# A change to a kernel

A Trainium2 kernel in raw Bass. Each change is traced through the code before it is run; then its result is given, and at the end why.

## The inputs

From the reference program:

~~~python
D_MODEL = 1024
BATCH = 1
SEQ = 512
DEPTH = 1
S5_GROUPS = 16
S5_GROUP_DIM = 16
S5_WIDTH = S5_GROUPS * S5_GROUP_DIM
S5_STATE = 64
S5_DT_MIN = 1e-3
S5_DT_MAX = 1e-1
MLSTM_HEADS = 4
MLSTM_HEAD_DIM = 96
MLSTM_WIDTH = MLSTM_HEADS * MLSTM_HEAD_DIM
MLSTM_CHUNK = 128
CONV_WIDTH = 4
FOX_HEADS = 6
FOX_HEAD_DIM = 64
FOX_WIDTH = FOX_HEADS * FOX_HEAD_DIM
FOX_BLOCK = 128
N_BRANCHES = 3
FFN_HIDDEN = -(-8 * D_MODEL // (3 * 256)) * 256
EPS = 1e-6
IN_SIZES = (S5_WIDTH,
            MLSTM_WIDTH,
            MLSTM_WIDTH,
            MLSTM_WIDTH,
            MLSTM_HEADS,
            MLSTM_HEADS,
            FOX_WIDTH,
            FOX_WIDTH,
            FOX_WIDTH,
            FOX_HEADS,
            N_BRANCHES * D_MODEL)
N_IN = S5_WIDTH + 3 * MLSTM_WIDTH + 2 * MLSTM_HEADS + 3 * FOX_WIDTH + FOX_HEADS + N_BRANCHES * D_MODEL
kernel_name = 'hybrid_s5_mlstm_fox_adaln'
~~~

The reference program's inputs, by name, type and shape:

~~~text
x: float32 [1, 512, 1024]
c: float32 [1, 1024]
mod_w: float32 [1, 1024, 6144]
mod_b: float32 [1, 6144]
norm1_g: float32 [1, 1024]
norm2_g: float32 [1, 1024]
w_in: float32 [1, 1024, 5646]
b_in: float32 [1, 5646]
s5_a_re: float32 [1, 16, 64]
s5_a_im: float32 [1, 16, 64]
s5_log_dt: float32 [1, 16]
s5_b_re: float32 [1, 16, 64, 16]
s5_b_im: float32 [1, 16, 64, 16]
s5_c_re: float32 [1, 16, 16, 64]
s5_c_im: float32 [1, 16, 16, 64]
s5_d: float32 [1, 256]
s5_w_glu: float32 [1, 256, 256]
mlstm_conv_w: float32 [1, 4, 384]
mlstm_conv_b: float32 [1, 384]
mlstm_wq: float32 [1, 4, 96, 96]
mlstm_wk: float32 [1, 4, 96, 96]
mlstm_norm_g: float32 [1, 384]
w_up_s5: float32 [1, 256, 1024]
w_up_mlstm: float32 [1, 384, 1024]
w_up_fox: float32 [1, 384, 1024]
w_out: float32 [1, 1024, 1024]
ffn_w1: float32 [1, 1024, 2816]
ffn_w3: float32 [1, 1024, 2816]
ffn_w2: float32 [1, 2816, 1024]
final_g: float32 [1024]
~~~

## The kernel

This version passes the check below. Parts that the changes do not touch are left out, as marked.

~~~python
import math
from contextlib import ExitStack
import concourse.bass as bass
from concourse import mybir
F32 = mybir.dt.float32
F32R = mybir.dt.float32r
I32 = mybir.dt.int32
ALU = mybir.AluOpType
ACT = mybir.ActivationFunctionType
AX = mybir.AxisListType
P = 128
D = 1024
KB = D // P
L = 512
NT = L // P
FF = 2816
NF = FF // P
# ... lines 18 to 48 left out
S_UP = NA
S_OUT = S_UP + KB
S_F1 = S_OUT + KB
# ... lines 52 to 58 left out
def build(nc, x, c, mod_w, mod_b, norm1_g, norm2_g, w_in, b_in, a_re, a_im, log_dt, b_re, b_im,
# ... lines 60 to 62 left out
    with es:
        base = (nc.sbuf_base + 127) // 128 * 128
        KiB = 1024
        def at(name, shape, dt, kib):
            return nc.alloc_sbuf_tensor_at(name, shape, dt, offset=base + int(kib * KiB))
        def sem(name):
            return es.enter_context(nc.semaphore(name))
# ... lines 70 to 77 left out
        ident = sm("ident", [P])
        negmask = sm("negmask", [P])
        ones = sm("ones", [P])
        vec = sm("vec", [P])
        s5c = sm("s5c", [P])
        modc = sm("modc", [48])
        gs1 = sm("gs1", [KB])
        gs2 = sm("gs2", [KB])
# ... lines 86 to 95 left out
        rstd = sm("rstd", [NT])
# ... lines 97 to 111 left out
        h_hi = at("h_hi", [P, KB, L], F32R, 7)
        h_lo = at("h_lo", [P, KB, L], F32R, 23)
# ... lines 114 to 117 left out
        raw = at("raw", [P, 4, KB, P], F32, 39)
        wlo = at("wlo", [P, 4, KB, P], F32R, 39)
# ... lines 120 to 194 left out
        XT = Z + 12.125
        xtok2 = at("xtok2", [P, NT, D], F32, XT)
        xT = at("xT", [P, KB, L], F32, XT + 16)
        mt = [at("mt0", [P, 3, L], F32, 115), at("mt1", [P, 3, L], F32, X)]
        sq = at("sq", [P, 2, L], F32, 115)
        sqa = at("sqa", [P, L], F32, 121)
        htmp = at("htmp", [P, 4, L], F32, 123)
        htm2 = at("htm2", [P, 4, L], F32, 131)
        whi4 = at("whi4", [P, 4, KB, P], F32R, 55)
        a_hi = at("a_hi", [P, NF, L], F32R, 71)
        a_lo = at("a_lo", [P, NF, L], F32R, 71 + 44)
        sil = at("sil", [P, 2, L], F32, 159)
        aa = at("aa", [P, 2, L], F32, 163)
        sq2 = at("sq2", [P, 2, L], F32, 159)
# ... lines 209 to 214 stand in the diff
        s_const = sem("constants_ready")
        s_zero = sem("zeroed_for_dma")
        s_rows = sem("rows2_loaded")
        s_rows1 = sem("rows1_loaded")
        s_ldt = sem("log_dt_repeated")
        s_x = [sem(f"x_loaded{i}") for i in range(NT)]
        s_mod0 = [sem(f"mod_first_loaded{i}") for i in range(KB)]
        s_small = sem("small_weights_loaded")
        s_s5w = sem("s5_weights_loaded")
        w_loaded = [sem(f"w_loaded{i}") for i in range(4)]
        w_hi = sem("w_hi_ready")
        w_lo = sem("w_lo_ready")
        w_mm = sem("w_chunk_multiplied")
# ... lines 228 to 241 left out
        s_mcol = sem("mod_group_columns")
        s_late = sem("late_mod_columns_ready")
        s_modc = sem("mod_columns_ready")
        s_ssq = sem("x_square_sums")
        s_std = sem("std_ready")
        s_xn = sem("x_normalised")
        s_xt = sem("x_transposed")
        s_xnc = sem("x_transposed_copied")
        s_hhi = sem("h_hi_ready")
        s_hs = sem("h_in_float32")
# ... lines 252 to 257 stand in the diff
        s_tab = sem("s5_tables")
        s_bpad = sem("s5_b_placed")
        s_bt = sem("s5_b_transposed")
        s_btc = sem("s5_b_copied")
        s_ct = sem("s5_c_transposed")
        s_ctc = sem("s5_c_powers_ready")
        s_u4 = sem("s5_u_by_chunk_position")
        s_vin = sem("s5_chunk_inputs")
        s_rot = sem("s5_inputs_rotated")
        s_scan = sem("s5_scans")
# ... lines 268 to 317 left out
        s_x2t = sem("x_retransposed")
        s_x2c = sem("x_retransposed_copied")
        s_up = sem("w_up_gated")
# ... lines 321 to 323 left out
        s_col = sem("columns_out")
        s_sq = sem("squares_ready")
        s_sqa = sem("squares_accumulated")
        s_sqmm = sem("squares_summed")
        s_rr = sem("rstd2_ready")
        s_gs2 = sem("scale2_ready")
        s_x1g = sem("x1_scaled")
        s_rb = sem("rstd_broadcast")
        s_h2 = sem("x1_over_rms")
        s_act = sem("act_products")
# ... lines 334 to 336 left out
        s_sil = sem("silu_ready")
        s_ahi = sem("act_hi_ready")
        s_alo = sem("act_lo_ready")
# ... lines 340 to 360 left out
        SLOT_LOADS = {}
        count = [0, 0, 0, 0]
        for s in range(S_F1):
            count[s % 4] += 16 * (3 if s == S_F or S_UP <= s < S_OUT else 1)
# ... lines 365 to 389 left out
        def _(sp_):
# ... lines 391 to 402 left out
            for s in range(3):
                sp_.dma_start(raw[:, s], win_cols(*A_CHUNKS[s])).then_inc(w_loaded[s], 16)
# ... lines 405 to 414 left out
            sp_.dma_start(raw[:, 3], win_cols(*A_CHUNKS[3])).then_inc(w_loaded[3], 16)
# ... lines 416 to 419 left out
            for s in range(4, NA):
                sp_.wait_ge(w_mm, s - 3)
                if s == S_F:
                    for c0, n, at0 in ((OFF_MF, MH, 0), (OFF_FF, FH, MH), (OFF_MI, MH, 32)):
                        sp_.dma_start(raw[:, s % 4, :, at0:at0 + n],
                                      w_in[:, c0:c0 + n].rearrange("(k p) n -> p k n", p=P)
                                      ).then_inc(w_loaded[s % 4], 16)
                else:
                    sp_.dma_start(raw[:, s % 4], win_cols(*A_CHUNKS[s])).then_inc(w_loaded[s % 4], 16)
# ... lines 429 to 450 left out
            for e in range(2 * KB):
                s = S_UP + e
                sp_.wait_ge(w_mm, s - 3)
                if e < KB:
                    for w, k0, k1 in ((w_up_s5, 0, 2), (w_up_m, 2, 5), (w_up_f, 5, 8)):
                        sp_.dma_start(raw[:, s % 4, k0:k1, :],
                                      w[:, e * P:(e + 1) * P].rearrange("(k p) n -> p k n", p=P)
                                      ).then_inc(w_loaded[s % 4], 16)
                else:
                    n = e - KB
                    sp_.dma_start(raw[:, s % 4], w_out[:, n * P:(n + 1) * P].rearrange("(k p) n -> p k n", p=P)
                                  ).then_inc(w_loaded[s % 4], 16)
# ... lines 463 to 465 left out
            sp_.dma_start(gfin[:], final_g.rearrange("(a n) -> a n", a=1).broadcast_to([P, D])).then_inc(s_gf, 16)
            with sp_.Fori(0, NF // 2) as i:
                for u in range(4):
                    s = S_F1 + u
                    sp_.wait_ge(w_mm, s - 3 + i * 4)
                    w = (w1, w3)[u % 2]
                    sp_.dma_start(raw[:, s % 4],
                                  w[:, bass.ds(i * (2 * P) + (u // 2) * P, P)].rearrange("(k p) n -> p k n", p=P)
                                  ).then_inc(w_loaded[s % 4], 16)
            with sp_.Fori(0, 2) as i:
                for u in range(12):
                    s = S_F2 + u
                    n, piece = divmod(u, 3)
                    sp_.wait_ge(w_mm, s - 3 + i * 12)
                    r0, nk = 8 * piece * P, W2K[piece]
                    sp_.dma_start(raw[:, s % 4, 0:nk, :],
                                  w2[r0:r0 + nk * P, bass.ds(i * (4 * P) + n * P, P)].rearrange("(k p) n -> p k n", p=P)
                                  ).then_inc(w_loaded[s % 4], 16)
# ... lines 484 to 489 left out
        def _(pool):
            steps = [0]
            nc.gpsimd.memset(ident[:], 0.0).then_inc(s_const, 1)
            nc.gpsimd.memset(negmask[:], 0.0).then_inc(s_const, 1)
            nc.gpsimd.memset(ones[:], 1.0).then_inc(s_const, 1)
# ... lines 495 to 505 left out
            def link(ins):
                steps[0] += 1
                ins.then_inc(pool_step, 1)
                pool.wait_ge(pool_step, steps[0])
# ... lines 510 to 550 left out
            for e in range(2, 18):
                n = e - 11
                if n >= 1:
                    pool.wait_ge(s_sq, n + 1)
                    if n == 1:
                        T(sqa[:], sq[:, 0], sq[:, 1], ALU.add).then_inc(s_sqa, 1)
                    else:
                        pool.wait_ge(s_sqa, n - 1)
                        T(sqa[:], sqa[:], sq[:, n % 2], ALU.add).then_inc(s_sqa, 1)
            for k in H2_POOL:
                pool.wait_ge(s_hf, k + 1)
                T(h_lo[:, k], htm2[:, k % 4], h_hi[:, k].bitcast(F32), ALU.subtract).then_inc(s_hlop, 1)
            pool.wait_ge(s_alo, NF)
            for n in range(1, KB - 1):
                pool.wait_ge(s_sq, KB + n + 1)
                if n == 1:
                    T(sqa2[:], sq2[:, 0], sq2[:, 1], ALU.add).then_inc(s_sqa, 1)
                else:
                    pool.wait_ge(s_sqa, KB - 3 + n)
                    T(sqa2[:], sqa2[:], sq2[:, n % 2], ALU.add).then_inc(s_sqa, 1)
        @block.scalar
        def _(act):
            steps = [0]
            def link(ins):
                steps[0] += 1
                ins.then_inc(act_step, 1)
                act.wait_ge(act_step, steps[0])
# ... lines 578 to 587 left out
            A(cf[:], s5c[:, 96:104], ACT.Silu).then_inc(s_cf, 1)
# ... lines 589 to 594 left out
            A(rstd[:], ssq[:], ACT.Sqrt, bias=epst[:, 0:1], scale=1.0 / D).then_inc(s_std, 1)
            act.wait_ge(s_scal, 1)
            A(sp[:, SN], sp[:, TH], ACT.Sin).then_inc(s_trig, 1)
            A(sp[:, SH], sp[:, TH], ACT.Sin, scale=0.5).then_inc(s_trig, 1)
            def tables():
                act.wait_ge(s_ang, NS5)
                A(tab_s[:], tab_c[:], ACT.Sin, scale=TURN).then_inc(s_tab, 1)
                link(A(tab_c[:], tab_c[:], ACT.Abs))
                A(tab_c[:], tab_c[:], ACT.Sin, bias=halfpi[:, 0:1], scale=-TURN).then_inc(s_tab, 1)
            def hi(s):
                act.wait_ge(w_loaded[s % 4], SLOT_LOADS[s])
                if s >= 4:
                    act.wait_ge(w_mm, s - 2)
                if s == S_F:
                    A(w_high(s)[:, :, 0:10], raw[:, s % 4, :, 0:10], ACT.Copy)
                    A(w_high(s)[:, :, 32:36], raw[:, s % 4, :, 32:36], ACT.Copy).then_inc(w_hi, 1)
                else:
                    A(w_high(s), raw[:, s % 4], ACT.Copy).then_inc(w_hi, 1)
            def evac(s):
                kind, i = A_CHUNKS[s]
                src = ps[s % 2]
                act.wait_ge(w_mm, s + 1)
                if kind == "f":
                    act.wait_ge(s_small, 16 * 15)
                    A(fz[:], src[0:36, :], ACT.Identity, bias=fbias[0:36, 0:1]).then_inc(s_evac, 1)
# ... lines 620 to 622 left out
                if kind == "u":
                    A(uj[:, i], src[:].rearrange("p (c j) -> p j c", j=4), ACT.Identity, bias=b).then_inc(s_evac, 1)
                elif kind in ("mqk", "fk"):
                    dst = {"mqk": mqk, "fk": kf}[kind]
                    A(dst[:, i], src[:], ACT.Identity, bias=b).then_inc(s_evac, 1)
                elif kind in ("mv", "fv"):
# ... lines 629 to 631 left out
                    A(vtmp[:, v % 2], src[:], ACT.Identity, bias=b).then_inc(s_evac, 1)
                elif kind == "mo":
                    act.wait_ge(s_halfb, 4)
                    A(mo[:, i], src[:], ACT.Tanh, bias=hb[:, 24 + i:25 + i], scale=0.5).then_inc(s_evac, 1)
                elif kind == "fq":
                    A(qf[:, i], src[:], ACT.Identity, bias=bq8[:, i:i + 1], scale=FD ** -0.5).then_inc(s_evac, 1)
                else:
# ... lines 639 to 646 left out
                    A(gates[:, i], src[:], ACT.Tanh, bias=hb[:, i:i + 1], scale=0.5).then_inc(s_evac, 1)
            def v_copy(v):
                act.wait_ge(s_vt, v + 1)
                src = ps[6][:].rearrange("p (t n) -> p t n", n=P)
                if v >= 3:
                    A(vf[:, :, (v - 3) * P:(v - 2) * P], src, ACT.Copy).then_inc(s_vc, 1)
# ... lines 653 to 656 left out
                for c0, c1 in zip(cuts, cuts[1:]):
                    h, d0 = divmod(c0, MD)
                    ins = A(vm[:, :, h, d0:d0 + c1 - c0], src[:, :, c0 - v * P:c1 - v * P], ACT.Copy)
                ins.then_inc(s_vc, 1)
            def fox_copy(n):
# ... lines 662 to 665 left out
                A(pt[:, n % 2, 0:P * (t + 1)], ps[5][:, 0:P * (t + 1)], ACT.Copy).then_inc(s_fc, 1)
            def fox_exp(n):
# ... lines 668 to 674 left out
                A(pf[:, n % 3, 0:ln], ps[3 + n % 2][:, 0:ln], ACT.Exp, bias=nmx[:, n % 2:n % 2 + 1],
                  accum_out=rsum[:, n:n + 1]).then_inc(s_fe, 1)
            def fox_hi(t):
                act.wait_ge(s_foc, t + 1)
                A(yf_hi[:, :, t * P:(t + 1) * P], fox[:, :, t * P:(t + 1) * P], ACT.Copy).then_inc(s_yhi, 1)
            def row_copy(n):
                act.wait_ge(s_mrow, n + 1)
                ln = PE_COLS[n][1] - PE_COLS[n][0]
                A(modrow[:, n, 0:ln], ps[4 + n][0:1, 0:ln], ACT.Copy).then_inc(s_mrowc, 1)
            for k in range(KB):
                act.wait_ge(s_xt, k + 1)
                A(xnT[:, k], ps[k % 4][:], ACT.Copy).then_inc(s_xnc, 1)
            row_copy(0)
            row_copy(1)
            hi(0)
            hi(1)
            for k in range(KB):
                act.wait_ge(s_modc, 2 + 2 * (k // 4))
                b, g = modc[:, k:k + 1], gs1[:, k:k + 1]
                if k % 2:
                    if k >= 3:
                        act.wait_ge(s_hlo, k - 1)
                    A(hs[:, 1], xnT[:, k], ACT.Identity, bias=b, scale=g).then_inc(s_hs, 1)
# ... lines 698 to 703 stand in the diff
                if 3 <= t < NA + 3:
                    evac(t - 3)
                if 11 <= t < 17:
                    v_copy(t - 11)
                if t == 7:
                    tables()
                if t == B_AT + 3:
                    act.wait_ge(s_bt, 4)
                    for g in range(4):
                        q, ut = divmod(g, 2)
                        A(bT[:, q, 4 * ut:4 * ut + 4, :].rearrange("p a b -> p (a b)"), ps[BT_BANK[g]][:],
                          ACT.Copy).then_inc(s_btc, 1)
                    blocks = bpad[:].rearrange("n q i j g p -> n (q i) j (g p)")
                    A(blocks[:, :, 0:3], blocks[:, :, 3:4].broadcast_to([P, 16, 3, 32]), ACT.Copy).then_inc(s_brep, 1)
                for ut in range(2):
                    if t == KM_AT[ut] + 3:
# ... lines 720 to 722 left out
                        for j in range(4):
                            ins = A(hkr[32 * j:32 * j + 32, 4 * ut:4 * ut + 4, 32 * j:P],
                                    lag[32 * j:32 * j + 32, :, 0:P - 32 * j], ACT.Copy)
                        ins.then_inc(s_kc, 1)
                if t == 16:
                    link(A(lf[:], fz[0:10, :], ACT.Abs))
                    link(A(lf[:], lf[:], ACT.Exp, scale=-1.0))
                    A(lf[:], lf[:], ACT.Ln, bias=1.0).then_inc(s_ln, 1)
# ... lines 731 to 733 left out
                if t in (10, 12, 14):
# ... lines 735 to 738 left out
                    A(ctmp[:], cx[:, ci], ACT.Tanh, scale=0.5).then_inc(s_convt, 1)
# ... lines 740 to 744 left out
                for h in range(MH):
                    a = MQK_AT[h]
                    if t == a + 3:
# ... lines 748 to 752 left out
                        A(qr[:, h % 2, :], ps[2][0:MD, :], ACT.Copy, scale=0.5).then_inc(s_mqkc, 1)
                        A(kr[:, h % 2, :], ps[5][0:MD, :], ACT.Copy, scale=0.5 * MD ** -0.5).then_inc(s_mqkc, 1)
# ... lines 755 to 759 left out
                for i in range(2):
                    if t == 33 + 2 * i:
                        act.wait_ge(s_glu, i + 1)
                        act.wait_ge(s_ymm, 2)
                        A(pb[:, i], ps[(2, 7)[i]][:], ACT.Tanh, scale=0.5).then_inc(s_glut, 1)
                if t == 36:
                    act.wait_ge(s_mvar, 1)
                    A(mrms[:], mrms[:], ACT.Sqrt, bias=epst[:, 0:1], scale=1.0 / MD).then_inc(s_mstd, 1)
                if t == 38:
                    act.wait_ge(s_y5, 2)
                    act.wait_ge(s_ms, NT * MH)
                    for i in range(2):
                        A(ys_hi[:, i].rearrange("p (c j) -> p j c", j=4), y5[:, i], ACT.Copy,
                          scale=0.5).then_inc(s_yhi, 1)
                if t == 42:
                    act.wait_ge(s_hm, 3)
                    for i in range(3):
                        A(ym_hi[:, i], hm[:, i], ACT.Identity, scale=ngh[:, i:i + 1]).then_inc(s_yhi, 1)
# ... lines 778 to 793 left out
                if 0 <= n < KB:
                    act.wait_ge(s_x2t, n + 1)
                    A(xT[:, n], ps[6][:], ACT.Copy).then_inc(s_x2c, 1)
                n = t - S_UP - 3
                if 0 <= n < KB:
                    for m in ([n - 1] if n else []) + ([n] if n == KB - 1 else []):
                        act.wait_ge(s_sum, 2 * (m + 1))
                        A(m_hi[:, m], mt[m % 2][:, 0], ACT.Copy, scale=0.5).then_inc(s_mhi, 1)
                n = t - S_OUT - 3
                if 0 <= n < KB:
                    act.wait_ge(s_col, n + 1)
# ... lines 805 to 848 stand in the diff
                        s = S_F1 + 4 + 2 * u + w
                        act.wait_ge(w_loaded[s % 4], SLOT_LOADS[s] + i * 16)
                        act.wait_ge(w_mm, i * 4 + (s - 3))
                        A(whi4[:, s % 4], raw[:, s % 4], ACT.Copy).then_inc(w_hi, 1)
            def hi_w2(q):
                s = S_F2 + q
                nk = W2K[q % 3]
                act.wait_ge(w_loaded[s % 4], SLOT_LOADS[s])
                act.wait_ge(w_mm, s - 3)
                A(whi4[:, s % 4, 0:nk], raw[:, s % 4, 0:nk], ACT.Copy).then_inc(w_hi, 1)
            def square2(n):
                act.wait_ge(s_col, KB + n + 1)
                if n >= 2:
                    act.wait_ge(s_sqa, KB - 2 + max(1, n - 2))
                A(sq2[:, n % 2], xT[:, n], ACT.Square).then_inc(s_sq, 1)
            for n in (NF - 2, NF - 1):
                u = n % 2
                act.wait_ge(w_mm, n * 2 + S_F1 + 1)
                A(sil[:, u], ps[2 * u][:], ACT.Silu).then_inc(s_sil, 1)
                act.wait_ge(s_act, n + 3)
                A(a_hi[:, n], aa[:, u], ACT.Copy).then_inc(s_ahi, 1)
# ... lines 870 to 879 left out
            act.wait_ge(s_sqmm, 2)
            A(rstd[:], ps[6][:, 8:8 + NT], ACT.Sqrt, bias=epst[:, 0:1], scale=1.0 / D).then_inc(s_std, 1)
            for t in range(NT):
                act.wait_ge(s_std, 4)
                act.wait_ge(s_og, t + 1)
                A(otok[:, t, 0:512], otok[:, t, 0:512], ACT.Copy, scale=rstd[:, t:t + 1]).then_inc(s_oa, 1)
        @block.vector
        def _(dve):
            V = nc.vector
            steps = [0]
            def link(ins):
                steps[0] += 1
                ins.then_inc(dve_step, 1)
                dve.wait_ge(dve_step, steps[0])
# ... lines 894 to 902 left out
            V.memset(warm2[:], 0.0).then_inc(s_act, 2)
# ... lines 904 to 929 left out
            def exact_exp(o, src):
# ... lines 931 to 933 left out
                ts(c_(KQ), c_(KQ), MAGIC, None, ALU.subtract)
# ... lines 935 to 948 left out
            ts(c_(KQ), c_(KQ), MAGIC, None, ALU.subtract)
# ... lines 950 to 1010 left out
            def c_masked():
                dve.wait_ge(s_ct, 1)
                dve.wait_ge(s_bpad, 4)
                for q in range(2):
                    V.tensor_tensor(dall[:, q, :, 0, :], ps[5][:, 256 * q:256 * q + 256].rearrange("n (i p) -> n i p", p=32),
                                    bmask[:, q].unsqueeze(1).broadcast_to([P, NS5, 32]), ALU.mult).then_inc(s_ctc, 1)
# ... lines 1017 to 1020 left out
            for k in range(KB):
                if k == 1:
                    dve.wait_ge(s_std, 1)
                    link(V.reciprocal(rstd[:], rstd[:]))
                    for t in range(NT):
                        V.tensor_scalar(xtok[:, t], xtok[:, t], rstd[:, t:t + 1], None, ALU.mult).then_inc(s_xn, 1)
# ... lines 1027 to 1040 left out
            def lo(s):
                dve.wait_ge(w_hi, s + 1)
                if s == S_F:
                    V.tensor_tensor(wlo[:, s % 4, :, 0:10], raw[:, s % 4, :, 0:10],
                                    w_high(s)[:, :, 0:10].bitcast(F32), ALU.subtract)
                    V.tensor_tensor(wlo[:, s % 4, :, 32:36], raw[:, s % 4, :, 32:36],
                                    w_high(s)[:, :, 32:36].bitcast(F32), ALU.subtract).then_inc(w_lo, 1)
                else:
                    V.tensor_tensor(wlo[:, s % 4], raw[:, s % 4], w_high(s).bitcast(F32),
                                    ALU.subtract).then_inc(w_lo, 1)
# ... lines 1051 to 1065 left out
            for k in range(KB):
# ... lines 1067 to 1078 left out
                V.tensor_tensor(h_lo[:, k], hs[:, k % 2], h_hi[:, k].bitcast(F32), ALU.subtract).then_inc(s_hlo, 1)
            lo(2)
            lo(3)
            def s5_rotate(ut):
# ... lines 1083 to 1094 left out
                V.tensor_tensor(pp[:, 1], pp[:, 1], pq[:, 1], ALU.subtract).then_inc(s_rot, 1)
# ... lines 1096 to 1134 left out
            def m_rows():
# ... lines 1136 to 1143 left out
                V.tensor_copy(sel[96:106, :], ident[96:106, 96:106]).then_inc(s_rows_m, 1)
# ... lines 1145 to 1199 left out
            def nft_row(t):
# ... lines 1201 to 1203 left out
                if t == 0:
                    dve.wait_ge(s_ms, NT * MH)
                    link(V.tensor_scalar(nft[:], ones[:, 0:2].unsqueeze(2).broadcast_to([P, 2, L]), 0.0, None,
# ... lines 1207 to 1211 left out
                link(V.tensor_scalar(v, fcum[:, 0:ln], fcum[:, P * t:P * t + 1], -1.0, ALU.subtract, ALU.mult))
                link(V.tensor_copy(n_hi, v))
                V.tensor_copy(row[64:74], v)
                V.tensor_tensor(row[32:42], v, n_hi.bitcast(F32), ALU.subtract)
                V.tensor_tensor(row[96:106], v, n_hi.bitcast(F32), ALU.subtract).then_inc(s_nft, 1)
# ... lines 1217 to 1240 left out
            def fox_lo(t):
                dve.wait_ge(s_yhi, 5 + t + 1)
                sl = slice(t * P, (t + 1) * P)
                V.tensor_tensor(yf_lo[:, :, sl], fox[:, :, sl], yf_hi[:, :, sl].bitcast(F32),
                                ALU.subtract).then_inc(s_ylo, 1)
            def merge_lo(n):
                dve.wait_ge(s_mhi, n + 1)
                V.scalar_tensor_tensor(out=m_lo[:, n], in0=mt[n % 2][:, 0], scalar=0.5,
                                       in1=m_hi[:, n].bitcast(F32), op0=ALU.mult,
                                       op1=ALU.subtract).then_inc(s_mlo, 1)
            def gated(n):
# ... lines 1252 to 1254 left out
                dve.wait_ge(w_mm, S_UP + n + 1)
                m0, banks = mt[n % 2], ((0, 1, 2), (3, 4, 7))[n % 2]
                for b in range(3):
                    V.scalar_tensor_tensor(out=m0[:, b], in0=gates[:, 8 * b + n], scalar=1.0,
                                           in1=ps[banks[b]][:], op0=ALU.add, op1=ALU.mult).then_inc(s_up, 1)
                for b in (1, 2):
                    dve.wait_ge(*((s_up, 3 * (n + 1)) if b == 1 else (s_sum, 2 * n + 1)))
                    V.tensor_tensor(m0[:, 0], m0[:, 0], m0[:, b], ALU.add).then_inc(s_sum, 1)
            def residual(n, bank, g0):
                V.scalar_tensor_tensor(out=xT[:, n], in0=ps[bank][:], scalar=modc[:, g0 + n:g0 + n + 1],
                                       in1=xT[:, n], op0=ALU.mult, op1=ALU.add).then_inc(s_col, 1)
# ... lines 1266 to 1276 left out
                    ins = V.scalar_tensor_tensor(out=macc[g][:], in0=slab[:, q % 4], scalar=cf[:, k:k + 1],
                                                 in1=macc[g][:], op0=ALU.mult, op1=ALU.add)
                ins.then_inc(s_slabd, 1)
            def late_columns(g):
                dve.wait_ge(s_mcol, g + 1)
                m0 = 8 * LATE[g]
                ins = V.tensor_tensor(modc[:, m0:m0 + 8], ps[LATE_BANK[g]][:, 0:8],
                                      vec[:, V_MOD + m0:V_MOD + m0 + 8], ALU.add)
                ins.then_inc(s_late, 1)
                if LATE[g] == 4:
# ... lines 1287 to 1292 stand in the diff
                if t == 39:
                    nft_row(3)
                if t in (39, 42, 45):
                    fox_out((t - 39) // 3)
                if t in (41, 44):
                    fox_out_copy((t - 41) // 3)
                if t >= 4:
                    lo(t)
                if t == 1:
                    coefficients()
# ... lines 1303 to 1365 left out
                if t == 38:
                    for i in range(2):
                        dve.wait_ge(s_yhi, i + 1)
                        V.scalar_tensor_tensor(out=ys_lo[:, i].rearrange("p (c j) -> p j c", j=4), in0=y5[:, i],
                                               scalar=0.5,
                                               in1=ys_hi[:, i].bitcast(F32).rearrange("p (c j) -> p j c", j=4),
                                               op0=ALU.mult, op1=ALU.subtract).then_inc(s_ylo, 1)
# ... lines 1373 to 1377 left out
                if t == 42:
                    for i in range(3):
                        dve.wait_ge(s_yhi, 2 + i + 1)
                        V.scalar_tensor_tensor(out=ym_lo[:, i], in0=hm[:, i], scalar=ngh[:, i:i + 1],
                                               in1=ym_hi[:, i].bitcast(F32), op0=ALU.mult,
                                               op1=ALU.subtract).then_inc(s_ylo, 1)
# ... lines 1384 to 1402 left out
                        merge_lo(n)
                for q in range(max(0, 3 * (t - SLAB_T)), min(32, 3 * (t - SLAB_T) + 3)):
                    add_slab(q)
                for g in range(4):
                    if t == LATE_AT[g] + 2:
                        late_columns(g)
                n = t - S_OUT - 3
                if 0 <= n < KB:
                    if n == 0:
                        dve.wait_ge(s_late, 1)
# ... lines 1413 to 1428 stand in the diff
                                       in1=h_hi[:, k].bitcast(F32), op0=ALU.add, op1=ALU.subtract
                                       ).then_inc(s_hlo, 1)
            dve.wait_ge(s_std, 2)
            V.reciprocal(rstd[:], rstd[:]).then_inc(s_rr, 1)
            dve.wait_ge(s_rb, 1)
            for k in range(KB):
                dve.wait_ge(s_x1g, k + 1)
# ... lines 1436 to 1448 stand in the diff
                V.tensor_tensor(aa[:, u], sil[:, u], ps[2 * u + 1][:], ALU.mult).then_inc(s_act, 1)
# ... lines 1450 to 1456 stand in the diff
                    for w in range(2):
                        s = S_F1 + 4 + 2 * u + w
                        dve.wait_ge(w_hi, i * 4 + (s + 1))
                        V.tensor_tensor(wlo[:, s % 4], raw[:, s % 4], whi4[:, s % 4].bitcast(F32),
                                        ALU.subtract).then_inc(w_lo, 1)
            def lo_w2(q):
                s = S_F2 + q
                nk = W2K[q % 3]
                dve.wait_ge(w_hi, s + 1)
                V.tensor_tensor(wlo[:, s % 4, 0:nk], raw[:, s % 4, 0:nk], whi4[:, s % 4, 0:nk].bitcast(F32),
                                ALU.subtract).then_inc(w_lo, 1)
            def column2(n):
                dve.wait_ge(w_mm, S_F2 + 3 * (n + 1))
                residual(n, 4 + n % 2, 40)
            for n in (NF - 2, NF - 1):
                act_product(n, n % 2, lambda a: a[:, n])
                if n == NF - 2:
# ... lines 1474 to 1486 left out
            V.reciprocal(rstd[:], rstd[:]).then_inc(s_std, 1)
            dve.wait_ge(s_std, 4)
            for t in range(NT):
                dve.wait_ge(s_fin, NT + t + 1)
                V.scalar_tensor_tensor(out=otok[:, t, 512:D], in0=ps[FBANK[NT + t]][:], scalar=rstd[:, t:t + 1],
                                       in1=gfin[:, 512:D], op0=ALU.mult, op1=ALU.mult).then_inc(s_ot, 1)
        @block.tensor
        def _(pe):
            mm = nc.tensor.matmul
            tr = nc.tensor.transpose
            def split_mm(dst, w_h, w_l, m_h, m_l, first, last):
                mm(dst, w_h, m_l, start=first, stop=False)
                mm(dst, w_h, m_h, start=False, stop=False)
                return mm(dst, w_l, m_h, start=False, stop=last)
# ... lines 1501 to 1503 left out
            tr(ps[4][:, 0:P], rows2[:], ident[:]).then_inc(t_rows, 1)
            def turn_vectors():
                pe.wait_ge(s_rows1, 16 * len(ROWS1))
                tr(ps[6][:, 0:P], rows1[:], ident[:]).then_inc(t_rows, 1)
            def mod_rows(k):
# ... lines 1509 to 1511 left out
                for n, (c0, c1) in enumerate(PE_COLS):
                    ins = mm(ps[4 + n][0:1, 0:c1 - c0], cf[:, k:k + 1], (modA, modB)[k // 4][:, k % 4, c0:c1],
# ... lines 1514 to 1516 left out
            def x_transposes(k):
# ... lines 1518 to 1520 left out
                for t in range(NT):
                    ins = tr(ps[k % 4][:, t * P:(t + 1) * P], xtok[:, t, k * P:(k + 1) * P], ident[:])
                ins.then_inc(s_xt, 1)
            def keep_clock(n, bank=6):
                for _ in range(n):
                    mm(ps[bank][:, 0:2 * P], ident[:], ones[:].unsqueeze(1).broadcast_to([P, 2, P]),
                       start=True, stop=True)
            def mod_columns(bank, cols):
                for i in cols:
                    mm(ps[bank][:, i:i + 1], macc1st[:, i * P:(i + 1) * P], ones[:, 0:1], start=True, stop=True)
            def mod_row_columns(bank, n, cols):
                for i in cols:
                    c0 = i * P - PE_COLS[n][0]
                    ins = mm(ps[bank][:, i:i + 1], modrow[:, n, c0:c0 + P], ones[0:1, 0:1], start=True, stop=True)
                return ins
            def b_transposes(g):
                q, ut = divmod(g, 2)
                pe.wait_ge(s_bpad, 4)
                for j in range(4):
                    ins = tr(ps[BT_BANK[g]][:, j * P:(j + 1) * P],
                             bpad[:, q, 4 * ut + j].rearrange("n j g p -> n (j g p)"), ident[:])
                ins.then_inc(s_bt, 1)
            keep_clock(7)
# ... lines 1544 to 1609 left out
            def m_qk(h):
# ... lines 1611 to 1619 left out
                if h == 3:
                    pe.wait_ge(s_late, 1)
# ... lines 1622 to 1655 left out
            def glu(n):
                pe.wait_ge(s_wglu, 16)
                pe.wait_ge(s_y5l, 16 * 16)
                if n == 0:
                    pe.wait_ge(s_mqkc, 2 * MH)
                    pe.wait_ge(s_late, 2)
# ... lines 1662 to 1676 left out
            def fox_score_pair(pair):
# ... lines 1678 to 1691 left out
                for b, own in heads:
                    mm(b, qf[own, i, tok], kf[own, i, 0:ln], start=False, stop=True).then_inc(s_fs, 1)
# ... lines 1694 to 1705 left out
            def fox_pv(n):
                t, h = divmod(n, FH)
                pe.wait_ge(s_fc, n + 1)
                if h == 0:
                    pe.wait_ge(*((s_fo, t) if t else (s_late, 3)))
# ... lines 1711 to 1735 left out
            def jobs(t):
# ... lines 1737 to 1742 left out
                if t == 17:
                    pe.wait_ge(s_rt, 1)
                    pe.wait_ge(s_vc, 6)
                    for i in range(NT):
                        ins = tr(ps[6][:, i * 36:(i + 1) * 36], rt[:, i * P:(i + 1) * P], ident[0:36, 0:36])
# ... lines 1748 to 1788 left out
            pe.wait_ge(w_lo, 1)
            for k in range(KB):
                pe.wait_ge(s_hlo, k + 1)
                for s in range(2):
                    if k == 0:
                        pe.wait_ge(w_lo, s + 1)
                    ins = split_mm(ps[s][:], whi[:, s, k], wlo[:, s, k], h_hi[:, k], h_lo[:, k], k == 0, k == KB - 1)
                    if k == KB - 1:
                        ins.then_inc(w_mm, 1)
            for s in range(2, NA):
                pe.wait_ge(w_lo, s + 1)
                pe.wait_ge(s_evac, s - 1)
                for k in range(KB):
                    ins = split_mm(ps[s % 2][:], w_high(s)[:, k], wlo[:, s % 4, k], h_hi[:, k], h_lo[:, k],
# ... lines 1803 to 1805 left out
                ins.then_inc(w_mm, 1)
                jobs(s)
            def x_again(n):
# ... lines 1809 to 1811 left out
                else:
                    pe.wait_ge(s_x2c, n)
                for t in range(NT):
                    ins = tr(ps[6][:, t * P:(t + 1) * P], xtok2[:, t, n * P:(n + 1) * P], ident[:])
                ins.then_inc(s_x2t, 1)
            for n in range(KB):
                s = S_UP + n
                pe.wait_ge(w_lo, s + 1)
# ... lines 1820 to 1823 left out
                elif n == 1:
                    pe.wait_ge(s_fe, NT * FH)
                    pe.wait_ge(s_late, 4)
                else:
                    pe.wait_ge(s_up, 3 * (n - 1))
                k = 0
                for b, (y_h, y_l, nk, need) in enumerate(((ys_hi, ys_lo, 2, 2), (ym_hi, ym_lo, 3, 5),
                                                          (yf_hi, yf_lo, 3, 9))):
                    if n == 0:
                        pe.wait_ge(s_ylo, need)
                    for i in range(nk):
                        ins = split_mm(ps[banks[b]][:], whi[:, s % 3, k], wlo[:, s % 4, k], y_h[:, i], y_l[:, i],
                                       i == 0, i == nk - 1)
                        k += 1
                ins.then_inc(w_mm, 1)
                if n:
                    x_again(n - 1)
            def square_columns(src, first):
                for t in range(NT):
                    ins = mm(ps[5][:, t:t + 1], src[:, t * P:(t + 1) * P], ones[:, 0:1],
                             start=(first and t == 0), stop=(not first and t == NT - 1))
                return ins
            for n in range(KB):
                s = S_OUT + n
                pe.wait_ge(w_lo, s + 1)
                pe.wait_ge(*((s_up, 3 * (KB - 1)) if n < 2 else (s_col, n - 1)))
                for k in range(KB):
# ... lines 1851 to 1895 stand in the diff
                        s = S_F1 + 4 + 2 * u + w
                        pe.wait_ge(w_lo, i * 4 + (s + 1))
                        if w == 0:
                            pe.wait_ge(s_act, i * 2 + (3 + u))
                        for k in range(KB):
                            ins = split_mm(ps[2 * u + w][:], whi4[:, s % 4, k], wlo[:, s % 4, k], h_hi[:, k],
                                           h_lo[:, k], k == 0, k == KB - 1)
                        ins.then_inc(w_mm, 1)
            with pe.Fori(0, 2) as i:
                for n in range(4):
                    pe.wait_ge(s_col, i * 4 + (KB + n - 1))
                    kk = 0
                    for piece in range(3):
                        s = S_F2 + 3 * n + piece
                        pe.wait_ge(w_lo, i * 12 + (s + 1))
                        for k in range(W2K[piece]):
                            if n == 0 and (kk == 0 or kk >= NF - 2):
                                pe.wait_ge(s_alo, max(kk + 1, NF - 2))
                            ins = split_mm(ps[4 + n % 2][:], whi4[:, s % 4, k], wlo[:, s % 4, k],
                                           a_hi[:, kk], a_lo[:, kk], kk == 0, kk == NF - 1)
                            kk += 1
                        ins.then_inc(w_mm, 1)
            for g in range(2 * NT):
                half, t = divmod(g, NT)
                if g == 0:
                    pe.wait_ge(s_col, KB + 4)
                if g == NT:
                    pe.wait_ge(s_sqa, 2 * (KB - 2))
                    pe.wait_ge(s_sq, 2 * KB)
                    for t_ in range(NT):
                        cols = slice(t_ * P, (t_ + 1) * P)
                        mm(ps[6][:, 8 + t_:9 + t_], sqa2[:, cols], ones[:, 0:1], start=True, stop=False)
                        ins = mm(ps[6][:, 8 + t_:9 + t_], sq2[:, (KB - 1) % 2, cols], ones[:, 0:1],
                                 start=False, stop=True)
                    ins.then_inc(s_sqmm, 1)
                    pe.wait_ge(s_col, 2 * KB)
                if g == 2 * NT - 1:
                    pe.wait_ge(s_og, 1)
                for i in range(4):
                    ins = tr(ps[FBANK[g]][:, i * P:(i + 1) * P], xT[:, 4 * half + i, t * P:(t + 1) * P], ident[:])
# ... lines 1936 to 1956 left out
~~~

## The check

Each version is built for the chip and then run in the instruction-level simulator with its race detector on. The run must end, and the outputs must be finite and agree with the reference within bounds. A version can fail by a data race, a semaphore race, a deadlock, NaN or inf, wrong values, a read of memory that it has not written, or a refusal by the build. The simulator fills memory that was never written with NaN and refuses most reads of bytes that still belong to an earlier tile. The race detector takes semaphore waits and drains, with what follows from them, as order. Queue order serves between TensorE's matmuls and transposes, except in the row-tile case below; on another engine it does not order a compute instruction's write after an earlier compute instruction's read, whatever the distance. It also counts as data races, when nothing orders them, two engines on one PSUM bank and 32-partition quadrant, reads included; two matmuls from different row tiles of one tiling mode into one bank and quadrant; and two Pool instructions in which different Q7 cores both read or both write the same 16 partitions, the cores being counted from each operand's start partition. A wait on an engine's compute instruction covers its earlier compute instructions. Most reads of SBUF or PSUM bytes last written under another tensor's name are refused, padding included.

## Change 1, to the kernel above

~~~diff
--- before.py
+++ after.py
@@ -209,6 +209,12 @@
         sqa2 = at("sqa2", [P, L], F32, 163)
         gfin = at("gfin", [P, D], F32, 167)
         x1g = at("x1g", [P, KB, L], F32, XT)
+        z_hi = at("z_hi", [P, KB, L], F32R, 83)
+        z_lo = at("z_lo", [P, KB, L], F32R, 99)
+        rbs = at("rbs", [P, L], F32, 139)
+        sacc = at("sacc", [P, 2, P], F32, 141)
+        bcol = at("bcol", [P, 2], F32, 142)
+        zt = at("zt", [P, 2, L], F32, 143)
         otok = at("otok", [P, NT, D], F32, 71)
         assert 171 <= XT
         ps = [es.enter_context(nc.psum_tensor(f"bank{i}", [P, 512], F32)) for i in range(8)]
@@ -252,6 +258,13 @@
         s_hlo = sem("h_lo_ready")
         s_evac = sem("w_in_chunk_out")
         s_wglu = sem("w_glu_loaded")
+        s_zhi = sem("x1_scaled_hi")
+        s_zlo = sem("x1_scaled_lo")
+        s_shw = sem("shift_times_w_summed")
+        s_shc = sem("shift_column_product")
+        s_shb = sem("shift_column_copied")
+        s_rbs = sem("rstd_rows_copied")
+        s_zt = sem("first_pair_normalised")
         s_scal = sem("s5_scalar_inputs")
         s_trig = sem("s5_trig")
         s_ang = sem("s5_angles")
@@ -698,6 +711,13 @@
                 A(h_hi[:, k], xnT[:, k], ACT.Identity, bias=b, scale=g).then_inc(s_hhi, 1)
             hi(2)
             hi(3)
+            def scaled(n):
+                if n == 0:
+                    act.wait_ge(s_gs2, 1)
+                    act.wait_ge(s_x2t, KB)
+                    act.wait_ge(s_up, 3 * KB)
+                A(z_hi[:, n], xT[:, n], ACT.Copy, scale=gs2[:, n:n + 1]).then_inc(s_zhi, 1)
+                A(x1g[:, n], xT[:, n], ACT.Copy, scale=gs2[:, n:n + 1]).then_inc(s_x1g, 1)
             for t in range(1, S_F1):
                 if t >= 4:
                     hi(t)
@@ -805,44 +825,57 @@
                     if n >= 2:
                         act.wait_ge(s_sqa, max(1, n - 2))
                     A(sq[:, n % 2], xT[:, n], ACT.Square).then_inc(s_sq, 1)
-            def scaled(n):
-                A(x1g[:, n], xT[:, n], ACT.Copy, scale=gs2[:, n:n + 1]).then_inc(s_x1g, 1)
-            act.wait_ge(s_gs2, 1)
-            act.wait_ge(s_x2t, KB)
+                    scaled(n)
+            def hi4(s, need):
+                act.wait_ge(w_loaded[s % 4], SLOT_LOADS[s])
+                act.wait_ge(w_mm, need)
+                A(whi4[:, s % 4], raw[:, s % 4], ACT.Copy).then_inc(w_hi, 1)
             A(warm[:], epst[:], ACT.Sqrt)
-            for n in range(S_F1 - 3 - S_OUT):
-                scaled(n)
             for n in range(S_F1 - 3 - S_OUT, KB):
+                act.wait_ge(s_col, n + 1)
                 if n == KB - 1:
-                    act.wait_ge(w_mm, S_F1 - 1)
-                    for s in range(S_F1, S_F1 + 2):
-                        act.wait_ge(w_loaded[s % 4], SLOT_LOADS[s])
-                        A(whi4[:, s % 4], raw[:, s % 4], ACT.Copy).then_inc(w_hi, 1)
-                act.wait_ge(s_col, n + 1)
+                    scaled(n)
                 act.wait_ge(s_sqa, n - 2)
                 A(sq[:, n % 2], xT[:, n], ACT.Square).then_inc(s_sq, 1)
-                scaled(n)
+                if n < KB - 1:
+                    scaled(n)
+                if n == KB - 3:
+                    hi4(S_F1, S_F1 - 2)
+                    hi4(S_F1 + 1, S_F1 - 1)
             act.wait_ge(s_sqmm, 1)
             A(rstd[:], ps[5][:, 0:NT], ACT.Sqrt, bias=epst[:, 0:1], scale=1.0 / D).then_inc(s_std, 1)
-            act.wait_ge(w_loaded[(S_F1 + 2) % 4], SLOT_LOADS[S_F1 + 2])
-            A(whi4[:, (S_F1 + 2) % 4], raw[:, (S_F1 + 2) % 4], ACT.Copy).then_inc(w_hi, 1)
+            hi4(S_F1 + 2, S_F1)
             for k in range(KB):
+                if k == 1:
+                    act.wait_ge(s_rb, 1)
+                    A(rbs[:], ps[5][:], ACT.Copy).then_inc(s_rbs, 1)
                 b = modc[:, 24 + k:25 + k]
                 act.wait_ge(s_h2, k + 1)
                 if k in H2_POOL:
                     A(htm2[:, k % 4], htmp[:, k % 4], ACT.Identity, bias=b)
                 A(h_hi[:, k], htmp[:, k % 4], ACT.Identity, bias=b).then_inc(s_hf, 1)
-            s = S_F1 + 3
-            act.wait_ge(w_loaded[s % 4], SLOT_LOADS[s])
-            act.wait_ge(w_mm, S_F1)
-            A(whi4[:, s % 4], raw[:, s % 4], ACT.Copy).then_inc(w_hi, 1)
+                if k == 3:
+                    hi4(S_F1 + 3, S_F1)
+            for s in range(S_F1 + 4, S_F1 + 6):
+                hi4(s, s - 3)
+            act.wait_ge(s_zt, 1)
+            act.wait_ge(s_shb, 1)
+            A(sil[:, 0], zt[:, 0], ACT.Silu, bias=bcol[:, 0:1]).then_inc(s_sil, 1)
+            act.wait_ge(s_act, 3)
+            A(a_hi[:, 0], aa[:, 0], ACT.Copy).then_inc(s_ahi, 1)
+            act.wait_ge(w_mm, S_F1 + 3)
+            A(sil[:, 1], ps[2][:], ACT.Silu).then_inc(s_sil, 1)
+            act.wait_ge(s_act, 4)
+            A(a_hi[:, 1], aa[:, 1], ACT.Copy).then_inc(s_ahi, 1)
+            for s in range(S_F1 + 6, S_F1 + 8):
+                hi4(s, s - 3)
             def silu_pair(i, u):
                 n = i * 2 + u
                 act.wait_ge(w_mm, n * 2 + (S_F1 + 1))
                 A(sil[:, u], ps[2 * u][:], ACT.Silu).then_inc(s_sil, 1)
                 act.wait_ge(s_act, n + 3)
                 A(a_hi[:, bass.ds(n, 1), :].rearrange("p a b -> p (a b)"), aa[:, u], ACT.Copy).then_inc(s_ahi, 1)
-            with act.Fori(0, NF // 2 - 1) as i:
+            with act.Fori(1, NF // 2 - 1) as i:
                 for u in range(2):
                     silu_pair(i, u)
                     for w in range(2):
@@ -1287,6 +1320,11 @@
                     dve.wait_ge(s_late, g + 1)
                     V.scalar_tensor_tensor(out=gs2[:], in0=modc[:, 32:40], scalar=1.0, in1=vec[:, V_N2:V_N2 + 8],
                                            op0=ALU.add, op1=ALU.mult).then_inc(s_gs2, 1)
+            def scaled_lo(n):
+                dve.wait_ge(s_zhi, n + 1)
+                V.scalar_tensor_tensor(out=z_lo[:, n], in0=xT[:, n], scalar=gs2[:, n:n + 1],
+                                       in1=z_hi[:, n].bitcast(F32), op0=ALU.mult, op1=ALU.subtract
+                                       ).then_inc(s_zlo, 1)
             for t in range(1, S_F1):
                 if t == S_UP + 3 + KB - 1:
                     gated(KB - 1)
@@ -1413,16 +1451,39 @@
                         dve.wait_ge(s_x2c, KB)
                     dve.wait_ge(w_mm, S_OUT + n + 1)
                     residual(n, n % 2, 16)
+                    if n:
+                        scaled_lo(n - 1)
             def lo4(s):
                 dve.wait_ge(w_hi, s + 1)
                 V.tensor_tensor(wlo[:, s % 4], raw[:, s % 4], whi4[:, s % 4].bitcast(F32),
                                 ALU.subtract).then_inc(w_lo, 1)
+            def shift_times_w(w):
+                s = S_F1 + w
+                dve.wait_ge(w_loaded[s % 4], SLOT_LOADS[s])
+                dve.wait_ge(s_late, 3)
+                for k in range(KB):
+                    if k == 0:
+                        ins = V.tensor_scalar(sacc[:, w], raw[:, s % 4, k], modc[:, 24:25], None, ALU.mult)
+                    else:
+                        ins = V.scalar_tensor_tensor(out=sacc[:, w], in0=raw[:, s % 4, k],
+                                                     scalar=modc[:, 24 + k:25 + k], in1=sacc[:, w], op0=ALU.mult,
+                                                     op1=ALU.add)
+                    if k < KB - 1:
+                        link(ins)
+                ins.then_inc(s_shw, 1)
             for n in range(S_F1 - 3 - S_OUT, KB):
-                if n == KB - 1:
-                    lo4(S_F1)
-                    lo4(S_F1 + 1)
                 dve.wait_ge(w_mm, S_OUT + n + 1)
                 residual(n, n % 2, 16)
+                scaled_lo(n - 1)
+                if n == KB - 3:
+                    shift_times_w(0)
+                    dve.wait_ge(s_shw, 1)
+                    lo4(S_F1)
+                    shift_times_w(1)
+                if n == KB - 2:
+                    dve.wait_ge(s_shw, 2)
+                    lo4(S_F1 + 1)
+            scaled_lo(KB - 1)
             def h2_lo(k):
                 dve.wait_ge(s_hf, k + 1)
                 V.scalar_tensor_tensor(out=h_lo[:, k], in0=htmp[:, k % 4], scalar=modc[:, 24 + k:25 + k],
@@ -1436,13 +1497,30 @@
                 if k >= 4:
                     dve.wait_ge(s_hf, k - 3)
                     dve.wait_ge(s_hlo, KB + k - 3 - sum(j <= k - 4 for j in H2_POOL))
-                V.tensor_tensor(htmp[:, k % 4], x1g[:, k], ps[3][:], ALU.mult).then_inc(s_h2, 1)
+                V.tensor_tensor(htmp[:, k % 4], x1g[:, k], ps[5][:], ALU.mult).then_inc(s_h2, 1)
                 if k and k - 1 not in H2_POOL:
                     h2_lo(k - 1)
                 if k == 1:
                     lo4(S_F1 + 2)
+                if k == 4:
+                    lo4(S_F1 + 3)
+                if k == 5:
+                    dve.wait_ge(s_shc, 1)
+                    V.tensor_copy(bcol[:], ps[6][:, 0:2]).then_inc(s_shb, 1)
             h2_lo(KB - 1)
-            lo4(S_F1 + 3)
+            dve.wait_ge(s_rbs, 1)
+            for w in range(2):
+                dve.wait_ge(w_mm, S_F1 + w + 1)
+                V.tensor_tensor(zt[:, w], ps[(4, 7)[w]][:], rbs[:], ALU.mult).then_inc(s_zt, 1)
+            lo4(S_F1 + 4)
+            dve.wait_ge(s_sil, 1)
+            dve.wait_ge(s_zt, 2)
+            V.scalar_tensor_tensor(out=aa[:, 0], in0=zt[:, 1], scalar=bcol[:, 1:2], in1=sil[:, 0], op0=ALU.add,
+                                   op1=ALU.mult).then_inc(s_act, 1)
+            dve.wait_ge(s_act, 3)
+            dve.wait_ge(s_ahi, 1)
+            V.tensor_tensor(a_lo[:, 0], aa[:, 0], a_hi[:, 0].bitcast(F32), ALU.subtract).then_inc(s_alo, 1)
+            lo4(S_F1 + 5)
             def act_product(n, u, dst):
                 dve.wait_ge(s_sil, n + 1)
                 dve.wait_ge(w_mm, n * 2 + (S_F1 + 2))
@@ -1450,7 +1528,10 @@
                 dve.wait_ge(s_act, n + 3)
                 dve.wait_ge(s_ahi, n + 1)
                 V.tensor_tensor(dst(a_lo), aa[:, u], dst(a_hi).bitcast(F32), ALU.subtract).then_inc(s_alo, 1)
-            with dve.Fori(0, NF // 2 - 1) as i:
+            act_product(1, 1, lambda a: a[:, 1])
+            lo4(S_F1 + 6)
+            lo4(S_F1 + 7)
+            with dve.Fori(1, NF // 2 - 1) as i:
                 for u in range(2):
                     n = i * 2 + u
                     act_product(n, u, lambda a: a[:, bass.ds(n, 1), :].rearrange("p a b -> p (a b)"))
@@ -1851,45 +1932,50 @@
                     if n == 0 and k == KB - 2:
                         x_again(KB - 1)
                         pe.wait_ge(s_up, 3 * KB)
-                    if n == KB - 1 and k == KB - 2:
-                        pe.wait_ge(s_x2c, KB)
-                        pe.wait_ge(s_sqa, KB - 2)
-                        square_columns(sqa, True)
                     if n == 0:
                         pe.wait_ge(s_mlo, k + 1)
                     ins = split_mm(ps[n % 2][:], whi[:, s % 3, k], wlo[:, s % 4, k], m_hi[:, k], m_lo[:, k],
                                    k == 0, k == KB - 1)
                 ins.then_inc(w_mm, 1)
-            keep_clock(3)
-            pe.wait_ge(s_sq, KB)
-            square_columns(sq[:, (KB - 1) % 2], False).then_inc(s_sqmm, 1)
-            keep_clock(1)
-            pe.wait_ge(s_rr, 1)
-            for t in range(NT):
-                ins = mm(ps[3][:, t * P:(t + 1) * P], rstd[:, t:t + 1].broadcast_to([P, P]), ident[:],
-                         start=True, stop=True)
-            ins.then_inc(s_rb, 1)
-            keep_clock(4)
-            pe.wait_ge(w_lo, S_F1 + 2)
+            for k in range(KB):
+                pe.wait_ge(s_zlo, k + 1)
+                for w in range(2):
+                    s = S_F1 + w
+                    if k == 0:
+                        pe.wait_ge(w_lo, s + 1)
+                    ins = split_mm(ps[(4, 7)[w]][:], whi4[:, s % 4, k], wlo[:, s % 4, k], z_hi[:, k], z_lo[:, k],
+                                   k == 0, k == KB - 1)
+                    if k == KB - 1:
+                        ins.then_inc(w_mm, 1)
+                if k == 2:
+                    pe.wait_ge(s_x2c, KB)
+                    pe.wait_ge(s_sqa, KB - 2)
+                    square_columns(sqa, True)
+                    pe.wait_ge(s_sq, KB)
+                    square_columns(sq[:, (KB - 1) % 2], False).then_inc(s_sqmm, 1)
+                if k == 4:
+                    pe.wait_ge(s_shw, 2)
+                    for w in range(2):
+                        ins = mm(ps[6][:, w:w + 1], sacc[:, w], ones[:, 0:1], start=True, stop=True)
+                    ins.then_inc(s_shc, 1)
+                    pe.wait_ge(s_rr, 1)
+                    for t in range(NT):
+                        ins = mm(ps[5][:, t * P:(t + 1) * P], rstd[:, t:t + 1].broadcast_to([P, P]), ident[:],
+                                 start=True, stop=True)
+                    ins.then_inc(s_rb, 1)
             for k in range(KB):
                 if k in H2_POOL:
                     pe.wait_ge(s_hlop, H2_POOL.index(k) + 1)
                 else:
                     pe.wait_ge(s_hlo, KB + k + 1 - sum(j < k for j in H2_POOL))
-                for w in range(3):
-                    s = S_F1 + w
-                    if k == 0 and w == 2:
+                for w in range(2):
+                    s = S_F1 + 2 + w
+                    if k == 0:
                         pe.wait_ge(w_lo, s + 1)
-                    ins = split_mm(ps[w][:], whi4[:, s % 4, k], wlo[:, s % 4, k], h_hi[:, k], h_lo[:, k],
+                    ins = split_mm(ps[2 + w][:], whi4[:, s % 4, k], wlo[:, s % 4, k], h_hi[:, k], h_lo[:, k],
                                    k == 0, k == KB - 1)
                     if k == KB - 1:
                         ins.then_inc(w_mm, 1)
-            s = S_F1 + 3
-            pe.wait_ge(w_lo, s + 1)
-            for k in range(KB):
-                ins = split_mm(ps[3][:], whi4[:, s % 4, k], wlo[:, s % 4, k], h_hi[:, k], h_lo[:, k],
-                               k == 0, k == KB - 1)
-            ins.then_inc(w_mm, 1)
             with pe.Fori(0, NF // 2 - 1) as i:
                 for u in range(2):
                     for w in range(2):
~~~

### Trace

1. Hunks in order.
- New SBUF names, in KiB: `z_hi` 83–99, `z_lo` 99–115, `rbs` 139–141, `sacc` 141–142, `bcol` 142, `zt` 143–147.
- Seven new semaphores, `s_zhi` to `s_zt`.
- ACT: `scaled` moves up, takes three waits at n == 0, and also writes `z_hi`.
- ACT tail: `scaled(n)` runs in the `t` loop, `hi4` is new, `rbs` is copied from `ps[5]`, the first SiLU pair is peeled, `Fori` starts at 1.
- DVE: `scaled_lo` writes `z_lo`.
- DVE: `shift_times_w` reads `raw` and writes `sacc`; the `lo4` calls move.
- DVE: `htmp` reads `ps[5]` instead of `ps[3]`; `bcol` comes from `ps[6]`, `zt` from `ps[4]` and `ps[7]`.
- DVE: `act_product(1, ...)` is peeled, `Fori` starts at 1.
- PE: chunks S_F1 and S_F1+1 go to banks 4 and 7 from `z`; shift columns go to bank 6, the broadcast to bank 5, chunks +2 and +3 to banks 2 and 3; three `keep_clock` calls go.

2. Counts. S_F1 − 3 − S_OUT = 5, so the `t` loops cover n = 0..4 and the tails n = 5..7. `w_mm` reaches s + 1 when chunk s ends. PE still increments in chunk order S_F1, +1, +2, +3. `w_hi` and `w_lo` keep the order S_F1..S_F1+7, and `Fori` at i = 1 waits for `w_hi` ≥ 4 + S_F1 + 5, the increment of chunk S_F1+8. `s_act` starts at 2; the peeled products make 3 and 4. All counts agree.

3. Do `whi4` writes overtake readers of the `whi` slots? The declaration of `whi` is left out. PE reads `whi[:, s % 3]`. `hi4(S_F1, S_F1 - 2)` waits for the end of chunk S_F1−3, `hi4(S_F1 + 1, S_F1 - 1)` for S_F1−2, `hi4(S_F1 + 2, S_F1)` for S_F1−1. Whether slot numbers line up depends on S_F1 modulo 3 and 4, which is not printed. No finding can be formed.

4. Deadlock in the tail? ACT at n = 5 blocks on `w_mm` ≥ S_F1−1, the end of w_out chunk 6. PE's chunk 6 needs `s_col` ≥ 5 and `w_lo` from the `t` loop, both earlier. DVE at n = 5 waits `s_zhi` ≥ 5 (ACT `t` loop), and `w_loaded` for S_F1+1, whose DMA waits `w_mm` ≥ S_F1−2. PE chunk 7 needs `s_col` ≥ 6, given by `residual(5)` before those waits. PE k == 2 needs `s_sq` ≥ 8, which needs `s_col` ≥ 8 and `s_sqa` ≥ 5, independent of later PE work. PE k == 4 needs `s_rr`: DVE issues `scaled_lo(7)` (ACT `scaled(7)` precedes the last square), then waits `s_std` ≥ 2 from the Sqrt after `s_sqmm`. No cycle appears.

5. `raw` and `wlo` share KiB 39–55. `shift_times_w(0)` reads `raw` slot S_F1 % 4 after `w_loaded`; `lo4(S_F1)` overwrites it as `wlo`. `dve.wait_ge(s_shw, 1)` orders that write after the reads, and `dve.wait_ge(s_shw, 2)` does so for the second slot. The `sacc` chain is linked per k. Closed.

6. Bank 5. The square columns land at PE k == 2, ACT's Sqrt reads `ps[5][:, 0:NT]` after `s_sqmm`. The broadcast waits `s_rr`, which follows `s_std` ≥ 2, the Sqrt's increment, so the overwrite is ordered. The broadcast increments `s_rb` once.

7. Bank 5 after the broadcast has two readers.
- DVE: `dve.wait_ge(s_rb, 1)`, then for k = 0..7 `V.tensor_tensor(htmp[:, k % 4], x1g[:, k], ps[5][:], ALU.mult).then_inc(s_h2, 1)`.
- ACT: at k == 1, `act.wait_ge(s_rb, 1)` and `A(rbs[:], ps[5][:], ACT.Copy).then_inc(s_rbs, 1)`.

Both span all 128 partitions, so all four quadrants of the bank. Is the ACT copy ordered against each DVE read?
- DVE k = 0: ACT trip 0 waited `s_h2` ≥ 1 before the copy is issued. Ordered before.
- DVE k = 1: the copy stands above `act.wait_ge(s_h2, k + 1)` of trip 1, so ACT has observed only `s_h2` ≥ 1. DVE's only wait in this trip before the read is `s_x1g` ≥ 2, met by `scaled(1)` long before. `h2_lo(0)`, with its `s_hf` ≥ 1 wait, comes after the read, and that increment belongs to ACT trip 0, ahead of the copy. Unordered in both directions.
- DVE k = 2: `h2_lo(1)` follows this read too, and `lo4(S_F1 + 2)` waits on a `hi4` issued before the copy. Unordered as well.
- DVE k = 5..7: `s_hf` ≥ k − 3 ≥ 2 is ACT trip 1's `h_hi`, after the copy. Ordered.
- `dve.wait_ge(s_rbs, 1)` stands only after the whole loop.

The Trainium skill, "PSUM — Partial Sum Buffer", states that a ScalarE read and a VectorE read on one bank and quadrant collide, and the check counts this pair as a data race. No printed wait separates the copy from the reads at k = 1 and 2, and the loop bodies are printed around both.

8. Bank 6. The shift columns at k == 4 follow `pe.wait_ge(s_x2c, KB)` at k == 2, which covers ACT's reads of the retransposed x. Each of the two matmuls has `start=True, stop=True` and accumulates nothing, so cleared bits leave column 0's data intact. DVE's `bcol` copy waits `s_shc`; the removed `keep_clock` calls no longer write bank 6. Clean on the printed lines.

9. Banks 4, 7, 2, 3. The last `gated` reads 3, 4, 7; `pe.wait_ge(s_up, 3 * KB)` precedes the new writes. `zt` reads wait `w_mm` ≥ S_F1+1 and S_F1+2. ACT reads `ps[2]` after `w_mm` ≥ S_F1+3 and DVE reads `ps[3]` after S_F1+4. PE's loop at i = 0 writes banks 0 and 1 after `s_act` ≥ 3, banks 2 and 3 after `s_act` ≥ 4. Ordered.

10. Aliases. `a_hi` spans 71–115, so `z_hi` and `z_lo` lie under `a_hi[:, 6..21]`; those writes follow `w_mm` waits far past S_F1+2. The earlier owners of 83–115 and 139–147 are left out. `x1g` overwrites `xtok2` after `s_x2t` ≥ 8. `scaled_lo` reads `xT[:, n]` through `s_zhi`, which follows ACT's `s_col` wait.

11. Legality and values. Each new DVE instruction has at most one PSUM input, and all start at partition 0. The algebra holds: (x·gs2)W scaled by the broadcast rstd row, plus the column sum of shift·W per hidden unit in `bcol`.

12. Weighing. No build refusal, deadlock or count error shows. The ACT copy into `rbs` and DVE's reads of bank 5 at k = 1 and 2 lack order on every schedule. The unseen aliases of steps 3 and 10 stay open but carry no evidence. The forecast is a PSUM bank conflict reported as a data race.

Verdict before the run: it fails with a data race (chance of passing: 5 in 100).

### Result

The version failed with a data race.

~~~text
PsumBankConflict: PSUM bank conflict (core 0): Activation READ(bank5) and the earlier DVE READ(bank5) both use PSUM bank 5, partitions 0-31, and nothing orders them: the earlier instruction is DVE instruction #598 and engine Activation is only synchronized with DVE instructions through #597.
Prior Instruction I-2908 : DVE TensorTensor wait:S[x1_scaled]>=2 out=[dt.float32@htmp_170_set+512:[[2048, 128], [1, 512]]] in=[dt.float32@x1g_180_set+512:[[4096, 128], [1, 512]], dt.float32@bank5_set:[[512, 128], [1, 512]]] op=AluOpType.mult  update:S[x1_over_rms]++1
Current Instruction I-1481 : ACT Activation wait:S[rstd_broadcast]>=1 out=[dt.float32@rbs_183_set:[[512, 128], [1, 512]]] in=[dt.float32@bank5_set:[[512, 128], [1, 512]], 0, 1, 0] func=ActivationFunctionType.Copy  update:S[rstd_rows_copied]++1
~~~

## Trying a fix

Step 7 found this fault: DVE #598 (I-2908, `x1_over_rms`) is the k = 1 `htmp` read, and I-1481 is the ACT copy into `rbs`, which knows DVE only through #597, the k = 0 read. Copying after ACT's loop puts it behind `s_h2` ≥ 8 and so behind every `ps[5]` read.

~~~diff
--- before.py
+++ after.py
@@ -847,7 +847,4 @@
             hi4(S_F1 + 2, S_F1)
             for k in range(KB):
-                if k == 1:
-                    act.wait_ge(s_rb, 1)
-                    A(rbs[:], ps[5][:], ACT.Copy).then_inc(s_rbs, 1)
                 b = modc[:, 24 + k:25 + k]
                 act.wait_ge(s_h2, k + 1)
@@ -857,4 +854,6 @@
                 if k == 3:
                     hi4(S_F1 + 3, S_F1)
+            act.wait_ge(s_rb, 1)
+            A(rbs[:], ps[5][:], ACT.Copy).then_inc(s_rbs, 1)
             for s in range(S_F1 + 4, S_F1 + 6):
                 hi4(s, s - 3)
~~~

ACT's last trip waits for `s_h2` ≥ 8, so all eight DVE reads of bank 5 precede the copy. DVE waits for `s_rbs` only after `h2_lo(KB - 1)`, whose `s_hf` increment comes before the copy, so no cycle arises. Counts and space totals stay as they were. The main risk is a second fault in the aliases at 83–115, 139–147 or XT, whose earlier owners are partly left out. Chance of passing: 83 in 100.

The patched version passed the check.

The pass confirms that the copy behind `s_h2` ≥ 8 orders it against DVE's reads of bank 5, with no second fault in the simulator; the patched version was not run on a chip. The patch cures the fault. It gives up the copy's overlap with DVE's loop. `zt` stood behind ACT's last trip already, through the `s_hf` wait of `h2_lo(KB - 1)`; now the copy it needs comes after that trip as well. With the copy left where the change put it, a `dve.wait_ge(s_rbs, 1)` ahead of DVE's k = 1 read would also do (not run); with the copy moved, that wait would deadlock.

## Why change 1 failed

Two engines on one PSUM bank and quadrant need an order, reads included; the check and the Trainium skill, "PSUM — Partial Sum Buffer", agree. In the original kernel DVE was the only printed reader of the broadcast, in `ps[3]`, so no order between readers was needed there.

By that page a chip is harmed when the reads overlap: status 1004 and mostly wrong data for colliding readers (not run on a chip).

The trace in hindsight. Step 7 decided it. Its k = 2 pair is unordered on the printed lines but unreported; the patched version orders it too. Steps 3 and 10 rested on left-out declarations; the patched version keeps the lines they concern and passes, which settles both doubts for the simulator. Trips 3 and 4 were not listed: trip 3 has no `s_hf` wait of its own before its read and trip 4's own asks for `s_hf` ≥ 1 only, both after `h2_lo` calls that depend on the unprinted `H2_POOL`.

To carry over. When a change lets a second engine read or write a PSUM bank and quadrant that another engine's loop uses, check trip by trip which semaphore value each engine has seen; a shared wait on the producing matmul does not order the two readers against each other.
